# A change to a kernel

A Trainium2 kernel in raw Bass. Each change is traced through the code before it is run; then its result is given, and at the end why.

## The inputs

From the reference program:

~~~python
D_MODEL = 1024
BATCH = 1
SEQ = 512
DEPTH = 2
N_MIXERS = 2
ALPHA = (2 * DEPTH) ** 0.25
BETA = (8 * DEPTH) ** -0.25
LN_EPS = 1e-5
N_A = (DEPTH + 1) // 2
N_B = DEPTH // 2
D_FF = 2816
ML_HEADS = 4
ML_DQK = D_MODEL // (2 * ML_HEADS)
ML_DV = D_MODEL // ML_HEADS
ML_QK = ML_HEADS * ML_DQK
ML_PROJ = 2 * ML_QK + 2 * D_MODEL + 4 * ML_HEADS
CHUNK = 64
HEAD_DIM = 64
N_Q_HEADS = D_MODEL // HEAD_DIM
N_KV_HEADS = 4
GROUP = N_Q_HEADS // N_KV_HEADS
WINDOW = 128
BLOCK = 128
AT_PROJ = (N_Q_HEADS + 2 * N_KV_HEADS) * HEAD_DIM
MASK_VALUE = -1e30
HG_HEADS = 4
HG_DIM = 128
HG_WIDTH = HG_HEADS * HG_DIM
HG_CHUNK = 64
NSA_HEADS = 8
NSA_KV_HEADS = 2
NSA_GROUP = NSA_HEADS // NSA_KV_HEADS
NSA_DIM = 64
NSA_WIDTH = NSA_HEADS * NSA_DIM
NSA_KV_WIDTH = NSA_KV_HEADS * NSA_DIM
CMP_LEN = 32
CMP_STRIDE = 16
CMP_HIDDEN = 256
SLC_LEN = 64
SLC_TOP = 16
SLC_QBLOCK = 32
WINDOW_2 = 512
SWA_QBLOCK = 128
N_BRANCH = 3
MIX_WIDTH = HG_WIDTH + NSA_WIDTH
ROPE_THETA = 10000.0
def setup_inputs(seed=0):
    out = dict(first_inputs(seed))
    for name, value in second_inputs(seed + 1).items():
        if name != "x":
            out[name + "_2"] = value
    return out
def setup_inputs(seed=0):
    import zlib
    import numpy as np
    out = dict(_drawn_inputs(seed))
    spreads = {}
    factors = {'ml_norm_g': 8.0,
     'at_sink': 8.0,
     'hg_lb_logits_2': 8.0,
     'q_gain_2': 7.082,
     'k_gain_2': 7.718,
     'cmp_pe_k_2': 7.852}
    for name, (base, spread) in spreads.items():
        noise = np.random.default_rng([zlib.crc32(name.encode()), seed]).standard_normal(out[name].shape)
        drawn = base * np.exp(spread * noise) if base else spread * noise
        out[name] = __import__('jax').numpy.asarray(drawn.astype(out[name].dtype))
    for name, factor in factors.items():
        out[name] = (out[name] * factor).astype(out[name].dtype)
    return out
~~~

## The kernel

This version passes the check below. Parts that the changes do not touch are left out, as marked.

~~~python
from contextlib import ExitStack
import numpy as np
import concourse.bass as bass
from concourse import mybir
P = 128
T = 512
D = 1024
KD = D // P
FF = 2816
KF = FF // P
ALPHA = 4 ** 0.25
LN_EPS = 1e-5
# ... lines 13 to 21 left out
AX = mybir.AxisListType.X
F32 = mybir.dt.float32
# ... lines 24 to 31 stand in the diff
V_SINK = 16
V_LB = 32
# ... lines 34 to 71 left out
    at, spans = 0, {}
# ... lines 73 to 85 left out
    def up(self, name, *key, by=1):
        self.n[name] = self.n.get(name, 0) + by
        self.value[name, key] = self.n[name]
        return self.sem(name), by
    def also(self, name, *key):
        self.value[name, key] = self.n[name]
    def at(self, name, *key):
        return self.sem(name), self.value[name, key] if self.known else 1
# ... lines 94 to 104 left out
def along(ap, n):
    return ap[:, :, None].broadcast_to([ap.shape[0], ap.shape[1], n])
def blocks(ap, f=P):
    return ap.rearrange("p (i f) -> p i f", f=f)
# ... lines 109 to 117 left out
        self.up, self.at, self.also = self.tally.up, self.tally.at, self.tally.also
        sb = self.sb = lambda name, shape, dt=F32, scope=ctx: scope.enter_context(nc.sbuf_tensor(name, shape, dt))
        self.ps = ctx.enter_context(nc.psum_tensor("ps", [P, 8, 512], F32))
# ... lines 121 to 126 left out
        self.vc = sb("vc", [P, V_N])
        self.res = sb("res", [P, P])
        self.ident = self.res[:, :]
        self.tmps = sb("tmp", [P, 5, T])
        self.tmp = [self.tmps[:, i, :] for i in range(5)]
        self.z = [self.tmps[:, 2 * i:2 * i + 2, :].rearrange("p a n -> p (a n)") for i in range(2)]
        self.rows = sb("rows", [P, 2, D])
# ... lines 134 to 138 left out
    def bank(self, i):
        return self.ps[:, i, :]
# ... lines 141 to 221 left out
class Norm:
    def __init__(self, c, n, kind, by, first, row=None, then=None):
        self.c, self.n, self.kind, self.by, self.row, self.then = c, n, kind, by, row, then
# ... lines 225 to 229 left out
    def bank(self, h, i):
        return self.c.bank(self.banks[h] + i)
# ... lines 232 to 256 left out
        ins = t.matmul(b, xl[:, k, sl], wh, start=False, stop=k == self.k - 1)
# ... lines 258 to 354 left out
    def scale_v(self, v, i):
        c, n = self.c, self.n
        x, st = c.xr[:, i, :], c.st[:, i, :]
        H = lambda ap, h: ap[:, 4 * P * h:4 * P * h + 4 * P]
# ... lines 359 to 433 left out
        a.activation(c.tmp[4], x, SQUARE, accum_out=st[:, 2 * h:2 * h + 1]).then_inc(*c.up("nsq", n, h, i))
# ... lines 435 to 520 left out
        self.c, self.s, self.u0, self.before, self.hh, self.hl = c, s, u0, before, hh, hl
        self.nm = nm.start(u0 + 2 * KF, KF)
    def bank(self, j, i):
        return self.c.bank((2 * j + i) % 4 + (self.before.banks[1] if self.before and j < 2 else 0))
# ... lines 525 to 576 left out
        self.nm = nm.start(u0, KD)
# ... lines 578 to 588 left out
class Mlstm:
# ... lines 590 to 592 left out
        self.c, self.u0, self.before = c, u0, before
        def sb(name, shape):
            return c.sb("m" + name, shape, F32, scope)
        self.q, self.k = [sb(f"q{i}", [P, T]) for i in range(2)], [sb(f"k{i}", [P, T]) for i in range(2)]
        self.v = [sb(f"v{i}", [P, 4, 2 * P]) for i in range(2)]
        self.og, self.hs = sb("o", [P, 8, T]), sb("h", [P, 8, T])
        self.tb = sb("tb", [P, 4 * P])
        self.le, self.ge, self.one, self.mean256 = (self.tb[:, i * P:(i + 1) * P] for i in range(4))
        self.nM, self.nm, self.fx = (sb(f"r{i}", [64, T])[:, :] for i in range(3))
        self.att = sb("at", [P, 4 * 64])
# ... lines 603 to 616 left out
        def put(slot, chunk, *steps):
            chunk += 4 * slot
            place.setdefault(chunk, []).extend(steps)
# ... lines 620 to 653 left out
    def bank(p):
        return p if p < 4 else p % 2
# ... lines 656 to 661 left out
        up, at = c.up, c.at
# ... lines 663 to 724 left out
    def scalar(self, a_):
        c, a = self.c, a_
        up, at = c.up, c.at
        g, f, e1, e2 = c.tmp[0:4]
        for kind, *x in self.steps:
# ... lines 730 to 774 left out
            elif kind == "qk":
                n, i = x
                s, _, (lo, hi) = self.keys(n, i)
                w, bias = self.wt[i % 2], self.att[:, s * 64 + 32 * (n % 2) + n // 2:s * 64 + 32 * (n % 2) + n // 2 + 1]
# ... lines 779 to 812 left out
        up, at = c.up, c.at
# ... lines 814 to 904 left out
        up, at = c.up, c.at
# ... lines 906 to 924 left out
class Window:
    units = 12 + KD
    blocks = [(t, i) for t in range(8) for i in range(4)]
    def __init__(self, c, u0, before, scope):
        self.c, self.u0, self.before = c, u0, before
        def sb(name, shape):
            return c.sb("w" + name, shape, F32, scope)
        self.q, self.k, self.vt = sb("q", [P, 8, T]), sb("k", [P, 2, T]), sb("v", [P, 4, 2 * P])
# ... lines 933 to 942 left out
        up, at = c.up, c.at
        self.before.lead_t(t, self.u0, [c.bank(m) for m in range(4)])
# ... lines 945 to 992 left out
    def scalar(self, a):
        c = self.c
        up, at = c.up, c.at
# ... lines 996 to 1007 left out
        for m in range(n_units + 4):
# ... lines 1009 to 1020 left out
            if 0 <= m - 4:
                n = m - 4
                x, i = self.blocks[n]
                if i == 3:
                    a.wait_ge(*at("wpv", n))
                    a.activation(c.xh[:, x, :], c.bank(6 + x % 2), COPY).then_inc(*up("xh", "w", x))
            if 0 <= m - 3 < n_units:
# ... lines 1028 to 1033 left out
                a.activation(self.pt[n % 2][:, :, 0:w], c.ps[:, 4:6, 0:w], COPY).then_inc(*up("wpt", n))
    def vector(self, v):
        c = self.c
        up, at = c.up, c.at
        v.tensor_scalar(self.nsink[:, :], c.col(V_SINK, 16), -1.0, 1.0, MULT, MULT).then_inc(*up("wns"))
        for p in range(12):
            c.lo(v, self.u0 + p + AHEAD)
            if p in (5, 6):
                v.wait_ge(*at("wturn", "v", p - 5))
                v.tensor_copy(self.vt[:, :, (p - 5) * P:(p - 4) * P], blocks(c.bank(p - 1))).then_inc(*up("wvt", p - 5))
# ... lines 1044 to 1047 left out
        for m in range(n_units + 4):
            if m < n_units:
# ... lines 1050 to 1064 left out
                v.tensor_reduce(sm[:, 0:2], s[:, :, 0:w], AX, MAX, negate=True).then_inc(*up("wmax", n))
# ... lines 1066 to 1068 left out
                v.tensor_tensor(sm[:, 4:6], sm[:, 0:2], c.col(V_SINK + 2 * x, 2), ADD).then_inc(*up("wmax", n, "es"))
            if 0 <= m - 1 < n_units:
# ... lines 1071 to 1073 left out
                v.tensor_tensor(sm[:, 2:4], sm[:, 2:4], sm[:, 4:6], ADD).then_inc(*up("winv", n, "sum"))
                v.wait_ge(*at("winv", n, "sum"))
                v.reciprocal(sm[:, 2:4], sm[:, 2:4]).then_inc(*up("winv", n))
# ... lines 1077 to 1084 left out
        up, at = c.up, c.at
# ... lines 1086 to 1106 left out
class Nsa:
    slots = "KV ck Q H0 cv gt hq0 hf0 HIa hq1 hf1 H1 hq2 hf2 HIb hq3 hf3 HGa HGb".split()
    chunks = {"KV": 1, "Q": 16, "HIa": 8, "HIb": 8, "HGa": 8, "HGb": 8}
    count = {"KV": 4, "Q": 4, "H0": 4, "H1": 4, "HIa": 2, "HIb": 2, "HGa": 2, "HGb": 2}
    banks_of = {"KV": (0, 1, 2, 3), "ck": (4,), "Q": (6, 7, 0, 1), "H0": (5,), "cv": (4,), "gt": (5,), "hq0": (6,), "hf0": (0,),
                "HIa": (1, 0), "hq1": (1,), "hf1": (0,), "H1": (1,), "hq2": (0,), "hf2": (1,), "HIb": (0, 1), "hq3": (0,),
                "hf3": (1,), "HGa": (0, 1), "HGb": (0, 1)}
# ... lines 1114 to 1120 stand in the diff
        self.c, self.l, self.u0, self.before, self.after = c, l, u0, before, after
        early = ExitStack()
        def sb(name, shape, dt=F32, scope=scope):
            return c.sb(f"{name}{l}", shape, dt, scope)
        def ring(name, n, shape, scope=scope):
            return [c.sb(f"{name}{l}{i}", shape, F32, scope) for i in range(n)]
        self.q, self.k, self.v = sb("nq", [P, 4, T]), sb("nk", [P, 2, T]), sb("nv", [P, 4, 2 * P])
# ... lines 1128 to 1134 stand in the diff
        self.ss, self.lbs, self.hgain = sb("hss", [P, 16]), sb("hlb", [P, 32]), sb("hgn", [P, P])
        self.htb = sb("htb", [P, 6 * 32])
        self.pp, self.pt = ring("np", 2, [P, 2, T]), sb("nt", [P, 2, T])
        self.xxh, self.xxl = sb("nxh", [P, 16, 62], F32R), sb("nxl", [P, 16, 62], F32R)
        self.ch, self.hid, self.mats = sb("nch", [62, 2, 2 * P]), sb("nh", [P, 2, 2, 32]), sb("nm", [P, 2, 160])
        self.kct = sb("nkt", [64, P])
        self.pc, self.pct = sb("npc", [P, 4, 64]), sb("npt", [64, T])
# ... lines 1142 to 1153 left out
        self.slot = {name: p for p, name in enumerate(self.slots)}
# ... lines 1155 to 1160 left out
    def turned(self, name, i):
        return 5 if name == "KV" else self.banks_of[name][i]
    def use(self, kind, *a):
        l, x = self.l, lambda name, *k: ("n" + name, self.l, *k)
# ... lines 1165 to 1174 stand in the diff
            done = {"lv": x("lk", *a), "bp": x("bk", *a), "val": ("hsq", l, a[0]), "hz": ("xl", f"n{l}", 4 + a[0])}[kind]
            return [(self.ring[(kind, *a)], done)]
        if kind == "turn":
            return [(5, x("tok"))]
        if kind in ("cs", "ct", "cp"):
            return [(7, {"cs": x("cm", a[0], "mask"), "ct": x("cpt", a[0]), "cp": x("cc", a[0])}[kind])]
        if kind == "h1":
            return [(7, x("hid", a[0]))]
# ... lines 1183 to 1195 left out
    def order(self, chunks):
        place, at, end = {}, self.first, lambda name: self.first[name] + self.chunks.get(name, 4)
# ... lines 1198 to 1209 stand in the diff
        put(38, ("h2", 0))
        put(41, ("hTc",))
        put(end("H1") + 1, ("h1", 1))
        put(end("H1") + 2, ("h2", 1))
        put(end("gt") + 2, ("turn",))
        for h, s in enumerate(self.level_start):
# ... lines 1216 to 1224 left out
        for m in range(32):
# ... lines 1226 to 1229 left out
            if i == 3:
# ... lines 1231 to 1233 left out
                if n % 2:
                    put(s + 2 * m + 4, ("xa", n // 2), turn=1)
        for x, (a, b, d) in enumerate(self.compressed_at):
            put(a, ("cs", x))
            put(b, ("ct", x))
            put(d, ("cp", x))
            put(max(d + 1, s + 2 * (8 * x + 7) + 5), ("xb", x))
        out = []
# ... lines 1242 to 1252 stand in the diff
        s.wait_ge(*c.at(*after))
        s.dma_start(self.gain[:, :, :, :], c.gain[l, :, 0:512].rearrange("p (a b n) -> p a b n", a=2, b=4)).then_inc(*c.up("ngain", l, by=16))
# ... lines 1255 to 1269 left out
        for b, before in self.banks.get(("hz", h), ()):
# ... lines 1271 to 1284 left out
    def tensor(self, t):
        c, l = self.c, self.l
        up, at = c.up, c.at
        for step in self.steps:
            kind, *a = step
            waits = [before for b, before in self.banks.get(step, ()) if before and step != ("mm", 0, 0)]
            later = waits[1:] if kind == "mm" and len(self.banks_of[self.slots[a[0]]]) == 2 else []
# ... lines 1292 to 1294 left out
            if kind == "mm":
# ... lines 1296 to 1324 left out
                elif name[0] == "H":
                    if q == 0:
                        t.wait_ge(*at("nxx", l, int(name[1])))
# ... lines 1328 to 1337 left out
            elif kind == "hT":
                name, i = a
# ... lines 1340 to 1350 stand in the diff
            elif kind == "h2":
                ch, = a
                t.wait_ge(*at("nmats", l))
                t.wait_ge(*at("nhid", l, ch))
                w2 = self.mats[:, ch, 32:160].rearrange("p (h f) -> p h f", h=2)
                for i in range(2):
                    ins = t.matmul(c.bank(7)[0:64, 0:64], self.hid[:, i, :, :].rearrange("p g n -> p (g n)"), w2[:, i, :], start=i == 0, stop=i == 1)
                ins.then_inc(*up("nh2", l, ch))
            elif kind == "hTc":
                t.wait_ge(*at("nhn", l, "kc", "sum"))
                t.transpose(c.bank(7)[:, 0:64], self.kct[:, :], c.ident[0:64, 0:64]).then_inc(*up("nturn", l, "kc"))
            elif kind == "turn":
                t.wait_ge(*at("nev", l, self.slot["gt"]))
                for i in range(4):
                    ins = t.transpose(c.bank(5)[:, i * 32:(i + 1) * 32], self.ao[0:32, i * P:(i + 1) * P], c.ident[0:32, 0:32])
                ins.then_inc(*up("nturn", l, "gt"))
            elif kind == "lv":
# ... lines 1368 to 1374 stand in the diff
                k, q = self.kq[h % 2][:, 0:T], self.kq[h % 2][:, T:2 * T]
                if half >= 32:
# ... lines 1377 to 1385 left out
            elif kind == "bp":
# ... lines 1387 to 1389 left out
                Q = lambda j: self.kq[h % 2][:, T + j * P:T + (j + 1) * P]
# ... lines 1391 to 1394 left out
            elif kind == "val":
# ... lines 1396 to 1398 left out
                for i in range(2):
                    t.wait_ge(*at("nbk", l, h, i))
                    t.wait_ge(*at("nevd" if i else "nev", l, self.slot["HIa" if h < 2 else "HIb"], i))
# ... lines 1402 to 1409 left out
            elif kind == "S":
# ... lines 1411 to 1413 left out
                t.wait_ge(*at("nfm", l, "Q", i))
# ... lines 1415 to 1436 left out
            elif kind == "rt":
# ... lines 1438 to 1446 stand in the diff
                if x == 0:
# ... lines 1448 to 1457 left out
            elif kind == "cp":
                x, = a
                if x == 0:
                    t.wait_ge(*at("ncm", l, "vc"))
                t.wait_ge(*at("ncpt", l, x))
                t.matmul(c.bank(7), self.vcm[:, :], self.pct[:, :], start=True, stop=True).then_inc(*up("ncp", l, x))
    def scalar(self, a):
        c, l = self.c, self.l
        up, at = c.up, c.at
        eps = c.col(V_EPS + 1)
        a.wait_ge(*at("nlb", l, "d"))
        a.activation(self.lbs[:, 4:12], self.lbs[:, 4:12], EXP).then_inc(*up("nlbx", l))
        for step in self.steps:
# ... lines 1471 to 1477 left out
            elif kind == "evac":
# ... lines 1479 to 1483 left out
                if name[:2] in ("HI", "HG"):
                    half = 2 * P * (name[2] == "b")
                    a.wait_ge(*at("nhalf", l, p))
                    if name[:2] == "HI":
                        a.activation(self.hv[:, 0:2, half:half + 2 * P], blocks(b, 2 * P), COPY).then_inc(*up("nev", l, p, 0))
# ... lines 1489 to 1491 left out
                    for i in range(2):
                        if i:
                            a.wait_ge(*at("gemm", "unit", last))
                        a.activation(self.kq[h % 2][:, T * i:T * i + T], c.bank(self.banks_of[name][i]), SILU).then_inc(*up("nev", l, p, i))
                    continue
                a.wait_ge(*at("gemm", "unit", last))
                if name[0] == "h":
                    h = int(name[2])
# ... lines 1500 to 1528 stand in the diff
                dst = (self.k if name == "KV" else self.q)[:, 0:n, i * P:(i + 1) * P]
                a.wait_ge(*at("nhT", l, name, i))
                a.activation(dst, blocks(c.bank(self.turned(name, i))[:, 0:n * P]), COPY,
                             scale=1.0 if name == "KV" else 0.125).then_inc(*up("nfm", l, name, i))
            elif kind == "cmp":
                ch, = x
                a.wait_ge(*at("nxa", l, ch))
                if ch:
                    a.wait_ge(*at("gemm", "unit", self.unit["H0"] + 3))
                a.activation(self.xxh[:, :, :], self.xx, COPY).then_inc(*up("nxh", l, ch))
            elif kind == "h1":
                ch, = x
                a.wait_ge(*at("nturn", l, "H", ch))
                if ch:
                    a.wait_ge(*at("nh2", l, 0))
# ... lines 1544 to 1553 stand in the diff
                a.activation(s, s, SQRT, bias=eps[0:64, :], scale=1.0 / 64).then_inc(*up("hsd", l, "kc"))
            elif kind == "hTc":
                a.wait_ge(*at("nturn", l, "kc"))
                a.activation(self.kc2[:, :], c.bank(7)[:, 0:64], COPY).then_inc(*up("nkc2", l))
            elif kind == "bp":
                h, i = x
                a.wait_ge(*at("nlp", l, h, 8 + i))
                a.wait_ge(*(at("nval", l, h - 1) if h else at("nturn", l, "gt")))
                a.activation(self.ao[:, 384 * i:384 * i + 384], c.bank(self.ring[step])[:, 0:384], COPY).then_inc(*up("nbk", l, h, i))
            elif kind == "val":
# ... lines 1564 to 1566 left out
                if h == 0:
                    a.wait_ge(*at("nhn", l, "kc", "sum"))
                    a.wait_ge(*at("nhn", l, "Q", 3, "sum"))
                else:
                    a.wait_ge(*at("nss", l, h - 1))
                a.activation(self.ho[:, h, :], b, COPY).then_inc(*up("nvo", l, h))
                a.activation(c.tmp[4], b, SQUARE).then_inc(*up("hsq", l, h))
            elif kind == "hr":
# ... lines 1575 to 1577 left out
                a.activation(s, s, SQRT, bias=eps, scale=1.0 / P).then_inc(*up("hsd", l, lo))
            elif kind == "S":
# ... lines 1580 to 1584 left out
                a.wait_ge(*at("nmx", l, m))
                for g in range(2):
                    a.activation(p[:, g, 0:w], c.bank(2 + g)[:, 0:w], EXP, bias=self.top[:, n % 2, i, g:g + 1],
                                 accum_out=self.sums[:, n % 2, i, g:g + 1]).then_inc(*up("nex", l, m, g))
            elif kind == "T":
# ... lines 1590 to 1594 left out
                a.activation(self.pt[:, 0, 0:w], c.bank(2)[:, 0:w], COPY).then_inc(*up("npt0", l, m))
            elif kind == "cs":
                i, = x
                p = self.pc[:, :, :].rearrange("p i (g n) -> p (i g) n", g=2)[:, :, 0:31]
                a.wait_ge(*at("ncm", l, i, "less"))
                a.activation(p, p, EXP).then_inc(*up("ncx", l, i))
            elif kind == "ct":
# ... lines 1602 to 1605 left out
                a.activation(self.pct[:, :], c.bank(7)[0:64, :], COPY).then_inc(*up("ncpt", l, i))
            elif kind == "cp":
                i, = x
                a.wait_ge(*at("ncp", l, i))
                a.wait_ge(*(at("nxb", l, i - 1) if i else at("nhT", l, "Q", 3)))
                a.activation(c.tmp[2], c.bank(7), COPY).then_inc(*up("ncc", l, i))
            elif kind == "rt":
                n, = x
                a.wait_ge(*at("nrt", l, n))
                a.wait_ge(*(at("no", l, n - 1) if n else at("nhn", l, "Q", 3, "sum")))
                a.activation(c.tmp[3], c.bank(7), COPY).then_inc(*up("nrr", l, n))
            elif kind == "store":
                k, = x
                if k == 0:
                    a.wait_ge(*at("gemm", "unit", self.unit["HGb"] + 1))
                a.wait_ge(*(at("nxb", l, k) if k < 4 else at("nhz", l, k - 4)))
# ... lines 1622 to 1633 stand in the diff
        cs = [self.lbs[:, 4 * i:4 * i + 4] for i in range(8)]
        l0, l1 = c.col(V_LB, 4), c.col(V_LB + 4, 4)
        v.tensor_tensor(cs[0], l0, l1, MAX).then_inc(*up("nlb", l, "a"))
        v.wait_ge(*at("nlb", l, "a"))
        v.tensor_tensor(cs[1], l0, cs[0], SUB)
        v.tensor_tensor(cs[2], l1, cs[0], SUB).then_inc(*up("nlb", l, "d"))
        v.memset(self.hid[:, :, :, 31:32], 0.0)
# ... lines 1641 to 1643 left out
        for i in range(2):
            v.memset(self.ad[i][:, :], 0.0).then_inc(*up("nlb", l, "ad"))
        v.wait_ge(*at("nlbx", l))
        v.tensor_tensor(cs[3], cs[1], cs[2], ADD).then_inc(*up("nlb", l, "s"))
        v.wait_ge(*at("nlb", l, "s"))
        v.reciprocal(cs[3], cs[3]).then_inc(*up("nlb", l, "r"))
        v.wait_ge(*at("nlb", l, "r"))
        v.tensor_tensor(cs[4], cs[1], cs[3], MULT)
        v.tensor_tensor(cs[5], cs[2], cs[3], MULT).then_inc(*up("nlb", l, "p"))
        v.wait_ge(*at("nlb", l, "p"))
        v.tensor_tensor(cs[5], cs[4], cs[5], ADD).then_inc(*up("nlb", l, "c"))
# ... lines 1655 to 1661 stand in the diff
                u = self.unit_begins(*x)
                if u is not None:
# ... lines 1664 to 1669 stand in the diff
                f = self.decay[h % 2][:, 0:T]
                v.wait_ge(*at("nlb", l, "1-lb"))
                v.wait_ge(*at("nev", l, p))
                v.tensor_scalar(f, f, cs[7][:, h:h + 1], cs[6][:, h:h + 1], MULT, ADD).then_inc(*up("nhf", l, h, "f"))
# ... lines 1674 to 1685 stand in the diff
                ch, = x
                b = c.bank(7)
                if ch:
                    v.wait_ge(*at("nh2", l, 1))
                    for g in range(2):
                        r = slice(32 * g, 32 * g + 31)
# ... lines 1692 to 1698 stand in the diff
                v.tensor_scalar(n, b[0:64, 0:64], s, None, MULT).then_inc(*up("nhn", l, "kc", "n"))
                v.wait_ge(*at("nhn", l, "kc", "n"))
                v.tensor_tensor(o1, n, self.rc[:, 0, :], MULT)
                v.tensor_tensor(o2[:, 0:32], n[:, 32:64], self.rc[:, 1, 0:32], MULT)
                v.tensor_tensor(o2[:, 32:64], n[:, 0:32], self.rc[:, 1, 32:64], MULT).then_inc(*up("nhn", l, "kc", "rot"))
                v.wait_ge(*at("nhn", l, "kc", "rot"))
                for g in range(2):
                    r = slice(32 * g, 32 * g + 31)
                    ins = v.tensor_tensor(self.kct[r, 64 * g:64 * g + 64], o1[r, :], o2[r, :], ADD)
                ins.then_inc(*up("nhn", l, "kc", "sum"))
            elif kind == "lv":
                self.level(v, *x)
            elif kind == "val":
                h, = x
                v.wait_ge(*at("hsq", l, h))
                v.tensor_reduce(self.ss[:, 4 * h:4 * h + 4], blocks(c.tmp[4]), AX, ADD).then_inc(*up("nss", l, h))
            elif kind == "hr":
                lo, hi = x
                s = self.ss[:, 4 * lo:4 * hi]
                v.wait_ge(*at("hsd", l, lo))
                v.reciprocal(s, s).then_inc(*up("nho", l, lo, "inv"))
                v.wait_ge(*at("nho", l, lo, "inv"))
# ... lines 1721 to 1727 left out
            elif kind == "hy":
                h, = x
                p = self.slot["HGa" if h < 2 else "HGb"]
                o, sg = blocks(self.ho[:, h, :]), self.kq[h // 2][:, 0:2 * T].rearrange("p (i f) -> p i f", f=2 * P)
                v.wait_ge(*at("nho", l, h))
                for i in range(2):
                    v.wait_ge(*at("nev", l, p, i))
# ... lines 1735 to 1741 stand in the diff
                v.wait_ge(*at("nev", l, self.slot["ckcv"[2 * ch:2 * ch + 2]]))
                if ch:
                    v.wait_ge(*at("nxx", l, 0))
                for g in range(2):
                    r = slice(64 * g, 64 * g + 64)
                    src = self.cc[r, ch, :].rearrange("p (n c) -> p c n", c=16)
                    pos = self.mats[r, ch, 0:32]
# ... lines 1749 to 1752 left out
                ins.then_inc(*up("nxa", l, ch))
            elif kind == "cmp":
                ch, = x
                v.wait_ge(*at("nxh", l, ch))
                v.tensor_tensor(self.xxl[:, :, :], self.xx, f32(self.xxh[:, :, :]), SUB).then_inc(*up("nxx", l, ch))
            elif kind == "S":
# ... lines 1759 to 1764 left out
                v.tensor_tensor(b, b, over(self.diag, 2), ADD).then_inc(*up("nmk", l, m))
                v.wait_ge(*at("nmk", l, m))
                v.tensor_reduce(self.top[:, n % 2, i, :], c.ps[:, 2:4, 0:(i + 1) * P], AX, MAX, negate=True).then_inc(*up("nmx", l, m))
# ... lines 1768 to 1772 left out
                    v.wait_ge(*at("nPV", l, m - 1))
                v.tensor_copy(self.pt[:, 1, 0:w], c.bank(3)[:, 0:w]).then_inc(*up("npt1", l, m))
# ... lines 1775 to 1788 stand in the diff
                v.wait_ge(*at("nrr", l, n))
                if n >= 2:
                    v.wait_ge(*at("nta", l, n // 2 - 1))
                v.tensor_tensor(c.tmp[n % 2], c.bank(4), c.tmp[3], MULT).then_inc(*up("no", l, n))
            elif kind == "cs":
                self.compressed(v, *x)
            elif kind == "store":
# ... lines 1796 to 1805 left out
    def level(self, v, h, m):
        c, l = self.c, self.l
        up, at = c.up, c.at
        kq, half, d = self.kq[h % 2], self.halves[m], self.decay[h % 2]
# ... lines 1810 to 1822 left out
        if m == 7:
# ... lines 1824 to 1828 left out
            v.tensor_scalar(kq[:, T:T + P], kq[:, T + 3 * P:T + 4 * P], d[:, o + 2:o + 3], None, MULT).then_inc(*up("nbx", l, h))
# ... lines 1830 to 1839 left out
        else:
            for r in range(0, P, 2 * half):
                ins = v.tensor_copy(ad[r:r + half, :, r + half:r + 2 * half], blocks(b)[r:r + half, :, r + half:r + 2 * half])
            ins.then_inc(*up("nlk", l, h, m))
        if m == 5:
# ... lines 1845 to 1847 left out
            for r in range(0, P, 32):
                ins = v.tensor_copy(ad[r:r + 32, :, r:r + 32], near[r:r + 32, :, :])
# ... lines 1850 to 1863 stand in the diff
        else:
            four = lambda y: y
# ... lines 1866 to 1880 stand in the diff
        v.tensor_tensor(four(o2)[..., hi], four(xn)[..., lo], trig(1, hi), MULT).then_inc(*e("rot"))
        v.wait_ge(*at("nhn", l, name, i, "rot"))
        v.tensor_tensor(o1, o1, o2, ADD).then_inc(*e("sum"))
    def compressed(self, v, x):
        c, l = self.c, self.l
        up, at = c.up, c.at
        e = lambda what: (*up("ncm", l, x, what),)
        eight = lambda y: blocks(y, 32)[:, :, 0:31]
# ... lines 1889 to 1895 left out
        v.tensor_tensor(p3, eight(c.bank(7)[:, 0:2 * P]), eight(self.cneg), ADD).then_inc(*e("mask"))
        v.wait_ge(*at("ncm", l, x, "mask"))
        v.tensor_reduce(m, p3, AX, MAX, negate=True).then_inc(*e("max"))
        v.wait_ge(*at("ncm", l, x, "max"))
        v.tensor_tensor(p3, p3, along(m, 31), ADD).then_inc(*e("less"))
        v.wait_ge(*at("ncx", l, x))
        v.tensor_reduce(s, p3, AX, ADD).then_inc(*e("sum"))
        v.wait_ge(*at("ncm", l, x, "sum"))
        v.reciprocal(s, s).then_inc(*e("inv"))
        v.wait_ge(*at("ncm", l, x, "inv"))
        s2 = s.rearrange("p (i g) -> p i g", g=2)
        v.tensor_tensor(s2, s2, self.gt[:, :, 3 * x::12], MULT).then_inc(*e("gate"))
        v.wait_ge(*at("ncm", l, x, "gate"))
        v.tensor_tensor(p3, p3, along(s, 31), MULT).then_inc(*e("part"))
        v.wait_ge(*at("ncm", l, x, "part"))
        v.tensor_tensor(p3, p3, eight(self.cone), MULT).then_inc(*e("p"))
    def gpsimd(self, g):
        c, l = self.c, self.l
        up, at = c.up, c.at
        g.wait_ge(*at("ngain", l))
        for w in range(2):
            for i in range(4):
                g.tensor_tensor(self.rk[:, w, i, :, :], self.gain[:, w, 1:3, :], over(self.trig[:, w, i, :], 2), MULT)
            g.tensor_tensor(self.rc[:, w, :], self.gain[0:64, w, 3, :], self.ctrig[:, w, :], MULT)
# ... lines 1920 to 1926 stand in the diff
                g.tensor_tensor(self.q[:, i, :], c.tmp[0], c.tmp[1], ADD).then_inc(*up("nta", l, i))
            elif kind == "xb":
# ... lines 1929 to 1931 left out
                g.tensor_tensor(self.q[:, i, :], self.q[:, i, :], c.tmp[2], ADD).then_inc(*up("nxb", l, i))
def build(nc, xin, xtin, wst, vec, row, tab, mats_in, gain, out, plan):
    with ExitStack() as ctx:
# ... lines 1935 to 1938 left out
        u, n, ffns, nm, rows, tables, after = 0, 0, 0, None, {}, {}, None
        for step in plan:
            kind, args = step[0], step[1:]
            before = nm
            if kind[:3] == "ffn":
                if kind == "ffn_ln":
                    nm = Norm(c, n, "ln", 0.5 / ALPHA, 4, args[0], args[1] if len(args) > 1 else None)
                elif kind == "ffn_rms":
                    nm = Norm(c, n, "rms", 1.0, 4, args[0])
                else:
                    nm = Norm(c, n, None, 1.0, 4)
# ... lines 1950 to 1953 left out
            else:
                with ExitStack() as scope:
# ... lines 1956 to 1959 left out
                    else:
                        mixer, ver = Nsa(c, args[0], u, before, after, scope), f"n{args[0]}"
                tables[u + 3] = mixer, after
                stages.append(mixer)
                u += mixer.units - KD
# ... lines 1965 to 1971 stand in the diff
            start.tensor(t)
# ... lines 1973 to 1988 left out
        def sync_program(s):
# ... lines 1990 to 1997 left out
            for h in range(2):
                for i in range(4):
                    s.wait_ge(*c.at("copied", h, i))
                    sl = slice(i * P, i * P + P)
                    s.dma_start(outs[:, 4 * h:4 * h + 4, sl], blocks(c.stored(h, i))).then_inc(*c.up("stored", by=16))
            s.wait_ge(*c.at("stored"))
        nothing = Nothing()
# ... lines 2005 to 2043 left out
def stream(inp, plan):
# ... lines 2045 to 2049 left out
    for step in plan:
# ... lines 2051 to 2053 left out
        elif step[0] in ("ffn_rms", "ffn_end"):
# ... lines 2055 to 2070 left out
        elif step[0] == "nsa":
            l = step[1]
            w = inp["w_in_2"][l]
            gate = np.full(P, -1)
# ... lines 2075 to 2083 left out
            rows = np.concatenate([512 + order, np.arange(512)])
# ... lines 2085 to 2089 left out
    def put(at, a):
        a = np.asarray(a).reshape(-1, P)
        v[:, at:at + a.shape[0]] = a.T
    v[:, V_EPS] = LN_EPS / ALPHA ** 2
    v[:, V_EPS + 1] = RMS_EPS
    for q, at in enumerate((0, 64, 32, 96)):
# ... lines 2096 to 2129 left out
def kernel(**inputs):
# ... lines 2131 to 2137 left out
    args = [nc.dram_tensor(k, a.shape, _mybir.dt.float32, kind="ExternalInput").ap() for k, a in arrays.items()]
    args.append(nc.dram_tensor("out_0", [D, T], _mybir.dt.float32, kind="ExternalOutput").ap())
# ... lines 2140 to 2142 left out
~~~

## The check

Each version is built for the chip and then run in the instruction-level simulator with its race detector on. The run must end, and the outputs must be finite and agree with the reference within bounds. A version can fail by a data race, a semaphore race, a deadlock, NaN or inf, wrong values, a read of memory that it has not written, or a refusal by the build. The simulator fills memory that was never written with NaN and refuses most reads of bytes that still belong to an earlier tile.

## Change 1, to the kernel above

~~~diff
--- before.py
+++ after.py
@@ -24,8 +24,8 @@
 F32R = mybir.dt.float32r
 U32 = mybir.dt.uint32
 ADD, SUB, MULT, MAX, MIN = ALU.add, ALU.subtract, ALU.mult, ALU.max, ALU.min
-EXP, SQUARE, SQRT, COPY, IDENT, SILU, SIGM, LN, ABS = (
-    ACT.Exp, ACT.Square, ACT.Sqrt, ACT.Copy, ACT.Identity, ACT.Silu, ACT.Sigmoid, ACT.Ln, ACT.Abs)
+EXP, SQUARE, SQRT, COPY, IDENT, SILU, SIGM, LN, ABS, TANH = (
+    ACT.Exp, ACT.Square, ACT.Sqrt, ACT.Copy, ACT.Identity, ACT.Silu, ACT.Sigmoid, ACT.Ln, ACT.Abs, ACT.Tanh)
 V_EPS = 0
 V_GB = 4
 V_MNG = 8
@@ -1114,7 +1114,7 @@
     units = 35 + KD
     halves = (0, 1, 2, 4, 8, 16, 32, 64)
     decay_at = {1: 0, 2: 512, 4: 768, 8: 896, 16: 960, 32: 992, 64: 1008, 128: 1016}
-    level_start = (43, 59, 71, 87)
+    level_start = (43, 61, 73, 87)
     first_score = 32
     compressed_at = ((45, 47, 65), (60, 67, 69), (71, 73, 77), (85, 87, 91))
     def __init__(self, c, l, u0, before, after, scope):
@@ -1128,7 +1128,7 @@
         self.tb, self.kc2, self.vcm = sb("ntb", [P, 5 * P]), sb("nkc", [P, 64]), sb("nvc", [64, P])
         self.diag, self.cneg, self.cone = self.tb[:, 0:P], self.tb[:, P:3 * P], self.tb[:, 3 * P:]
         self.gt, self.st1 = sb("ng", [P, 4, 24]), sb("ns", [P, 64])
-        self.top, self.sums, self.rs = sb("nmx", [P, 2, 4, 2]), sb("nsu", [P, 2, 4, 2]), sb("nrs", [P, 2, 4, 2])
+        self.top, self.sums, self.rs = sb("nmx", [P, 2, 4, 2]), sb("nsu", [P, 2, 4, 2]), c.rows[:, 0, 0:T]
         self.kq, self.decay = ring("hkq", 2, [P, 2 * T + P]), ring("hd", 2, [P, 1024])
         self.hv, self.near = sb("hv", [P, 4, T]), sb("hn", [P, 4, 32])
         self.ad, self.ao = ring("had", 2, [P, T]), sb("hao", [P, 6 * P])
@@ -1165,10 +1165,10 @@
         if kind == "mm" and a[1] == 0:
             name = self.slots[a[0]]
             if name in ("KV", "Q"):
-                return [(b, x("hn", name, i, "n")) for i, b in enumerate(self.banks_of[name])]
+                return [(b, x("hn", name, i, "n") if name == "Q" else x("vt", i)) for i, b in enumerate(self.banks_of[name])]
             if len(self.banks_of[name]) == 2:
                 return [(b, x("evd" if i and name[:2] == "HI" else "ev", a[0], i)) for i, b in enumerate(self.banks_of[name])]
-            return [(self.banks_of[name][0], x("ev", a[0]))]
+            return [(self.banks_of[name][0], x("evd" if name[:2] in ("hq", "H0", "H1") else "ev", a[0]))]
         if kind == "hT":
             return [(self.turned(*a), x("fm", *a))]
         if kind in ("lv", "bp", "val", "hz"):
@@ -1198,12 +1198,16 @@
         def put(chunk, *steps, turn=5):
             place.setdefault(chunk, []).extend((turn, step) for step in steps)
         for i in range(4):
-            put(1 + 2 * i, ("hn", "KV", i))
-            put(4 + 2 * i, ("hT", "KV", i))
-            put(21 + 2 * i, ("hn", "Q", i))
-            put(25 + 3 * i, ("hT", "Q", i))
-        put(9, ("ca", 0))
-        put(11, ("cmp", 0))
+            put(1, ("hs", "KV", i))
+            put(2 + 2 * i, ("hn", "KV", i), ("vc", i))
+            put(5 + 2 * i, ("hT", "KV", i))
+            put(21, ("hs", "Q", i))
+            put(22 + 2 * i, ("hn", "Q", i))
+            put(25 + 2 * i, ("hT", "Q", i))
+        put(1, ("hv", "KV"))
+        put(21, ("hv", "Q"))
+        put(10, ("ca", 0))
+        put(12, ("cmp", 0))
         put(34, ("ca", 1))
         put(40, ("cmp", 1))
         put(36, ("h1", 0))
@@ -1242,11 +1246,11 @@
         for p, name in enumerate(self.slots):
             for q in range(self.chunks.get(name, 4)):
                 out.append(("mm", p, q))
+                if q == self.chunks.get(name, 4) - 1 and name != "HGb":
+                    out.append(("evac", p))
                 out += [step for _, step in sorted(place.pop(at[name] + q, []), key=lambda x: x[0])]
-            if name != "HGb":
-                out.append(("evac", p))
         out += [step for k in sorted(place) for _, step in sorted(place[k], key=lambda x: x[0])] + [("hz", 0), ("hz", 1)]
-        out += [("store", k) for k in range(4)] + [("evac", self.slot["HGb"]), ("ahead",), ("hy", 2), ("hy", 3)]
+        out += [("evac", self.slot["HGb"])] + [("store", k) for k in range(4)] + [("ahead",), ("hy", 2), ("hy", 3)]
         return out + [("store", k) for k in range(4, KD)]
     def tables(self, s, after):
         c, l = self.c, self.l
@@ -1340,11 +1344,11 @@
                 b = c.bank(self.turned(name, i))
                 t.wait_ge(*at("nhn", l, name, i, "sum"))
                 for j in range(2 if name == "KV" else 4):
-                    ins = t.transpose(b[:, j * P:(j + 1) * P], c.tmp[2][:, j * P:(j + 1) * P], c.ident)
+                    ins = t.transpose(b[:, j * P:(j + 1) * P], self.rotated(i)[:, j * P:(j + 1) * P], c.ident)
                 ins.then_inc(*up("nhT", l, name, i))
             elif kind == "h1":
                 ch, = a
-                t.wait_ge(*at("nev", l, self.slot[f"H{ch}"]))
+                t.wait_ge(*at("nevd", l, self.slot[f"H{ch}"]))
                 for i in range(2):
                     ins = t.transpose(c.bank(7)[:, 64 * i:64 * i + 62], self.ch[:, ch, i * P:(i + 1) * P], c.ident[0:62, 0:62])
                 ins.then_inc(*up("nturn", l, "H", ch))
@@ -1368,7 +1372,7 @@
                 h, m = a
                 half, b = self.halves[m], c.bank(self.ring[step])
                 if m == 0:
-                    t.wait_ge(*at("nev", l, self.slot[f"hq{h}"]))
+                    t.wait_ge(*at("nevd", l, self.slot[f"hq{h}"]))
                     t.wait_ge(*at("nhf", l, h, "k"))
                 else:
                     t.wait_ge(*at("nup", l, h, m - 1))
@@ -1438,9 +1442,7 @@
                 n, = a
                 t.wait_ge(*at("nrs", l, n))
                 for i in range(4):
-                    for g in range(2):
-                        ins = t.matmul(c.bank(7)[64 * g:64 * g + 64, i * P:(i + 1) * P],
-                                       self.rs[:, n % 2, i, g:g + 1].broadcast_to([P, 64]), c.ident, start=True, stop=True)
+                    ins = t.transpose(c.bank(7)[:, i * P:(i + 1) * P], self.rs[:, i * P:(i + 1) * P], c.ident)
                 ins.then_inc(*up("nrt", l, n))
             elif kind == "cs":
                 x, = a
@@ -1500,29 +1502,35 @@
                     if h >= 2:
                         a.wait_ge(*(at("nlp", l, h - 2, 9) if name[1] == "q" else at("nbx", l, h - 2)))
                     if name[1] == "q":
-                        ins = a.activation(self.kq[h % 2][:, T:2 * T], b, SILU)
+                        ins = a.activation(self.kq[h % 2][:, T:2 * T], b, TANH, scale=0.5)
                     else:
-                        ins = a.activation(self.decay[h % 2][:, 0:T], b, SIGM)
+                        ins = a.activation(self.decay[h % 2][:, 0:T], b, TANH, scale=0.5)
                 elif name[0] == "c":
                     ins = a.activation(self.cc[:, "kv".index(name[1]), :], b, COPY)
                 elif name[0] == "H":
-                    ins = a.activation(self.ch[:, int(name[1]), :], b[0:62, 0:2 * P], SILU)
+                    ins = a.activation(self.ch[:, int(name[1]), :], b[0:62, 0:2 * P], TANH, scale=0.5)
                 else:
-                    ins = a.activation(self.ao[0:32, 0:T], b[0:32, :], SIGM)
+                    ins = a.activation(self.ao[0:32, 0:T], b[0:32, :], TANH, scale=0.5)
                 ins.then_inc(*up("nev", l, p))
-            elif kind == "hn":
+            elif kind == "hs":
                 name, i = x
                 n = 2 * P if name == "KV" else T
                 b = c.bank(self.banks_of[name][i])
                 a.wait_ge(*at("gemm", "unit", self.unit[name] + 3))
-                if name == "KV":
-                    a.activation(self.v[:, i, :], b[:, 2 * P:T], COPY).then_inc(*up("nvt", l, i))
-                if (name, i) >= ("KV", 2) or name == "Q":
-                    a.wait_ge(*at("nhn", l, *self.chain(name, i, 2), "sq"))
+                if i >= 2:
+                    a.wait_ge(*at("nhn", l, name, i - 2, "sq"))
+                elif name == "Q":
+                    a.wait_ge(*at("nhT", l, "KV", 3))
                 a.activation(c.tmp[(0, 4)[i % 2]][:, 0:n], b[:, 0:n], SQUARE).then_inc(*up("nsq", l, name, i))
-                a.wait_ge(*at("nhn", l, name, i, "sq"))
-                s = self.stat(i)[:, 0:n // 64]
-                a.activation(s, s, SQRT, bias=eps, scale=1.0 / 64).then_inc(*up("hsd", l, name, i))
+            elif kind == "hv":
+                name, = x
+                s = self.stat(name)
+                a.wait_ge(*at("nhn", l, name, 3, "sq"))
+                a.activation(s, s, SQRT, bias=eps, scale=1.0 / 64).then_inc(*up("hsd", l, name))
+            elif kind == "vc":
+                i, = x
+                a.wait_ge(*at("nhn", l, "KV", i, "n"))
+                a.activation(self.v[:, i, :], c.bank(self.banks_of["KV"][i])[:, 2 * P:T], COPY).then_inc(*up("nvt", l, i))
             elif kind == "hT":
                 name, i = x
                 n = 2 if name == "KV" else 4
@@ -1544,10 +1552,10 @@
                 else:
                     a.wait_ge(*at("nlb", l, "ad"))
                 for g in range(2):
-                    ins = a.activation(self.hid[:, :, g, 0:31], c.bank(7)[:, 0:P].rearrange("p (h f) -> p h f", h=2)[:, :, 31 * g:31 * g + 31], COPY)
+                    ins = a.activation(self.hid[:, :, g, 0:31], c.bank(7)[:, 0:P].rearrange("p (h f) -> p h f", h=2)[:, :, 31 * g:31 * g + 31], COPY, scale=0.5)
                 ins.then_inc(*up("nhid", l, ch))
             elif kind == "h2" and x[0] == 0:
-                s = self.stat(0)[0:64, 8:9]
+                s = self.st1[0:64, 56:57]
                 a.wait_ge(*at("nh2", l, 0))
                 a.activation(self.pct[:, 0:64], c.bank(7)[0:64, 0:64], SQUARE, accum_out=s).then_inc(*up("nsq", l, "kc"))
                 a.wait_ge(*at("nsq", l, "kc"))
@@ -1622,12 +1630,8 @@
                 a.activation(c.xh[:, k, :], self.result(k), COPY).then_inc(*up("xh", f"n{l}", k))
     def result(self, k):
         return self.q[:, k, :] if k < 4 else self.c.bank(self.ring["hz", k - 4])
-    def stat(self, i):
-        return self.st1[:, 16 * (i % 2):16 * (i % 2) + 16]
-    @staticmethod
-    def chain(name, i, back):
-        n = (0 if name == "KV" else 4) + i - back
-        return ("KV", n) if n < 4 else ("Q", n - 4)
+    def stat(self, name):
+        return self.st1[:, 0:16] if name == "KV" else self.st1[:, 0:32]
     def vector(self, v):
         c, l = self.c, self.l
         up, at = c.up, c.at
@@ -1655,7 +1659,9 @@
         v.wait_ge(*at("nlb", l, "c"))
         v.tensor_tensor(cs[6], cs[4 + l], cs[4], SUB).then_inc(*up("nlb", l, "lb"))
         v.wait_ge(*at("nlb", l, "lb"))
-        v.tensor_scalar(cs[7], cs[6], -1.0, 1.0, MULT, ADD).then_inc(*up("nlb", l, "1-lb"))
+        v.tensor_scalar(cs[7], cs[6], -0.5, 0.5, MULT, ADD).then_inc(*up("nlb", l, "less"))
+        v.wait_ge(*at("nlb", l, "less"))
+        v.tensor_scalar(cs[6], cs[6], 0.5, 0.5, MULT, ADD).then_inc(*up("nlb", l, "1-lb"))
         for step in self.steps:
             kind, *x = step
             if kind == "mm":
@@ -1664,6 +1670,13 @@
                     c.lo(v, u + AHEAD)
             elif kind == "ahead":
                 c.lo(v, self.unit["HGb"] + 4)
+            elif kind == "evac" and self.slots[x[0]][:2] in ("hq", "H0", "H1"):
+                p, = x
+                name = self.slots[p]
+                b = c.bank(self.banks_of[name][0])
+                o, b = (self.kq[int(name[2]) % 2][:, T:2 * T], b) if name[0] == "h" else (self.ch[:, int(name[1]), :], b[0:62, 0:2 * P])
+                v.wait_ge(*at("nev", l, p))
+                v.scalar_tensor_tensor(out=o, in0=o, scalar=1.0, in1=b, op0=ADD, op1=MULT).then_inc(*up("nevd", l, p))
             elif kind == "evac" and self.slots[x[0]][:2] == "hf":
                 p, = x
                 h = int(self.slots[p][2])
@@ -1674,12 +1687,22 @@
                 v.wait_ge(*at("nhf", l, h, "f"))
                 if h >= 2:
                     v.wait_ge(*at("nlp", l, h - 2, 9))
-                v.tensor_scalar(self.kq[h % 2][:, 0:T], f, -1.0, 1.0, MULT, ADD).then_inc(*up("nhf", l, h, "k"))
+                v.tensor_scalar(self.kq[h % 2][:, 0:T], f, -0.5, 0.5, MULT, ADD).then_inc(*up("nhf", l, h, "k"))
             elif kind == "evac" and self.slots[x[0]][:2] == "HI":
                 p, = x
                 half = 2 * P * (self.slots[p][2] == "b")
                 v.wait_ge(*at("gemm", "unit", self.unit[self.slots[p]] + 1))
                 v.tensor_copy(self.hv[:, 2:4, half:half + 2 * P], blocks(c.bank(self.banks_of[self.slots[p]][1]), 2 * P)).then_inc(*up("nevd", l, p, 1))
+            elif kind == "hs":
+                name, i = x
+                n = 4 if name == "KV" else 8
+                v.wait_ge(*at("nsq", l, name, i))
+                v.tensor_reduce(self.st1[:, n * i:n * i + n], c.tmp[(0, 4)[i % 2]][:, 0:64 * n].rearrange("p (h d) -> p h d", d=64), AX,
+                                ADD).then_inc(*up("nhn", l, name, i, "sq"))
+            elif kind == "hv":
+                name, = x
+                v.wait_ge(*at("hsd", l, name))
+                v.reciprocal(self.stat(name), self.stat(name)).then_inc(*up("nhn", l, name, "inv"))
             elif kind == "hn":
                 self.head_norm(v, *x)
             elif kind == "h2":
@@ -1692,7 +1715,7 @@
                         ins = v.tensor_copy(self.vcm[r, 64 * g:64 * g + 64], b[r, 0:64])
                     ins.then_inc(*up("ncm", l, "vc"))
                     continue
-                s, n, o1, o2 = self.stat(0)[0:64, 8:9], self.pct[:, 64:128], self.pct[:, 128:192], self.pct[:, 192:256]
+                s, n, o1, o2 = self.st1[0:64, 56:57], self.pct[:, 64:128], self.pct[:, 128:192], self.pct[:, 192:256]
                 v.wait_ge(*at("hsd", l, "kc"))
                 v.reciprocal(s, s).then_inc(*up("nhn", l, "kc", "inv"))
                 v.wait_ge(*at("nhn", l, "kc", "inv"))
@@ -1735,7 +1758,7 @@
                 v.tensor_tensor(o, o, sg[:, :, h % 2 * P:h % 2 * P + P], MULT).then_inc(*up("nhy", l, h))
             elif kind == "turn":
                 v.wait_ge(*at("nturn", l, "gt"))
-                v.tensor_copy(self.gt[:, :, :], c.bank(5)[:, 0:P].rearrange("p (i f) -> p i f", f=32)[:, :, 0:24]).then_inc(*up("ntok", l))
+                v.tensor_scalar(self.gt[:, :, :], c.bank(5)[:, 0:P].rearrange("p (i f) -> p i f", f=32)[:, :, 0:24], 0.5, 0.5, MULT, ADD).then_inc(*up("ntok", l))
             elif kind == "ca":
                 ch, = x
                 v.wait_ge(*at("nmats", l))
@@ -1775,14 +1798,14 @@
             elif kind == "rs":
                 n, = x
                 gate = 3 * (n // 2) + 1 + n % 2
-                r = self.rs[:, n % 2, :, :]
+                r = self.sums[:, n % 2, :, :]
                 for g in range(2):
                     v.wait_ge(*at("nex", l, 4 * n + 3, g))
                 if n == 0:
                     v.wait_ge(*at("ntok", l))
-                v.reciprocal(r, self.sums[:, n % 2, :, :]).then_inc(*up("nrs", l, n, "inv"))
-                v.wait_ge(*at("nrs", l, n, "inv"))
-                v.tensor_tensor(r, r, self.gt[:, :, gate::12], MULT).then_inc(*up("nrs", l, n))
+                v.reciprocal(r, r).then_inc(*up("ninv", l, n, "inv"))
+                v.wait_ge(*at("ninv", l, n, "inv"))
+                v.tensor_tensor(r, r, self.gt[:, :, gate::12], MULT).then_inc(*up("ninv", l, n))
             elif kind == "o":
                 n, = x
                 v.wait_ge(*at("nPV", l, 4 * n + 3))
@@ -1850,14 +1873,16 @@
             ins.then_inc(*up("nlk", l, h, "near"))
         if half < 64:
             self.decays(v, h, 2 * half)
+    def rotated(self, i):
+        return self.c.tmp[(2, 0)[i % 2]]
     def head_norm(self, v, name, i):
         c, l = self.c, self.l
         up, at = c.up, c.at
         e = lambda what: (*up("nhn", l, name, i, what),)
         n = 4 if name == "KV" else 8
         heads = lambda y: y[:, 0:64 * n].rearrange("p (h d) -> p h d", d=64)
-        b, s = heads(c.bank(self.banks_of[name][i])), self.stat(i)[:, 0:n]
-        sq, xn, o1, o2 = heads(c.tmp[(0, 4)[i % 2]]), heads(c.tmp[1]), heads(c.tmp[2]), heads(c.tmp[3])
+        b, s = heads(c.bank(self.banks_of[name][i])), self.st1[:, n * i:n * i + n]
+        xn, o1, o2 = heads(c.tmp[1]), heads(self.rotated(i)), heads(c.tmp[3])
         if name == "KV":
             four = lambda y: y.rearrange("p (b g) d -> p b g d", b=2)
             trig = lambda w, d: self.rk[:, w, i, :, d][:, :, None, :].broadcast_to([P, 2, 2, len(range(64)[d])])
@@ -1866,15 +1891,14 @@
             trig = lambda w, d: over(self.rq[:, w, i, d], 8)
         if name == "KV" and i == 0:
             v.wait_ge(*at("nrope", l))
-        v.wait_ge(*at("nsq", l, name, i))
-        v.tensor_reduce(s, sq, AX, ADD).then_inc(*e("sq"))
-        v.wait_ge(*at("hsd", l, name, i))
-        v.reciprocal(s, s).then_inc(*e("inv"))
-        v.wait_ge(*at("nhn", l, name, i, "inv"))
+        if i == 0:
+            v.wait_ge(*at("nhn", l, name, "inv"))
         v.tensor_tensor(xn, b, along(s, 64), MULT).then_inc(*e("n"))
         v.wait_ge(*at("nhn", l, name, i, "n"))
-        if (name, i) != ("KV", 0):
-            v.wait_ge(*at("nhT", l, *self.chain(name, i, 1)))
+        if i >= 2:
+            v.wait_ge(*at("nhT", l, name, i - 2))
+        elif i:
+            v.wait_ge(*at("nhn", l, name, 3, "sq"))
         lo, hi = slice(0, 32), slice(32, 64)
         v.tensor_tensor(four(o1), four(xn), trig(0, slice(0, 64)), MULT)
         v.tensor_tensor(four(o2)[..., lo], four(xn)[..., hi], trig(1, lo), MULT)
@@ -1920,7 +1944,12 @@
             ins = g.tensor_tensor(self.rq[:, w, :, :], over(self.gain[:, w, 0, :], 4), self.trig[:, w, :, :], MULT)
         ins.then_inc(*up("nrope", l))
         for kind, *x in self.steps:
-            if kind == "xa":
+            if kind == "rs":
+                n, = x
+                g.wait_ge(*at("ninv", l, n))
+                g.wait_ge(*(at("nrt", l, n - 1) if n else at("nxx", l, 1)))
+                g.tensor_copy(blocks(self.rs, 64), along(self.sums[:, n % 2, :, :].rearrange("p i g -> p (i g)"), 64)).then_inc(*up("nrs", l, n))
+            elif kind == "xa":
                 i, = x
                 g.wait_ge(*at("no", l, 2 * i + 1))
                 g.wait_ge(*at("ncs", l, i))
@@ -1965,7 +1994,7 @@
                 nm = Norm(c, n, "rms", 1.0, 0, args[1]) if kind == "nsa" else Norm(c, n, "ln", 1.0 / ALPHA, 0, args[0])
                 stages.append(OutProj(c, u, ver, nm, mixer))
                 u += KD
-            rows[u - 3] = nm, ("nxx", args[0], 1) if kind == "nsa" else None
+            rows[u - 3] = nm, ("nrt", args[0], 7) if kind == "nsa" else None
             n += 1
         assert u == c.n_units, (u, c.n_units)
         def tensor_program(t):
~~~

### Trace

1. Hunks in order.
 - `TANH` is added. `level_start` becomes (43, 61, 73, 87).
 - `self.rs` becomes `c.rows[:, 0, 0:T]`, no longer its own tile.
 - `use`: a KV bank is released by `nvt`, and the hq, H0 and H1 banks by `nevd`.
 - `order`: `hs`, `hv`, `hn` and `vc` are separate steps. Evacuations precede the other steps of their last chunk. HGb's evacuation precedes the stores.
 - Tensor: `hT` reads `rotated(i)`; `h1` and `lv` wait on `nevd`; `rt` becomes four transposes.
 - Scalar: SILU and SIGM evacuations become TANH of half the input; `hs`, `hv`, `vc`; `hid` copied with 0.5; kc statistic at `st1[0:64, 56:57]`.
 - Vector: new constants in cs[6] and cs[7], a fused evacuation for hq/H0/H1, `hs`/`hv`, gates by 0.5 and 0.5, `rs` in place on `sums`, `head_norm` with tmp[2] and tmp[0] in turn.
 - GpSimd: broadcasts `sums` into `rs`. The row load waits on `nrt` 7.

2. Algebra of the gates. With t = tanh(x/2), sigmoid is 0.5 + 0.5t and silu is 0.5·x·(1+t). The forget value should be lb + (1-lb)(0.5 + 0.5t), that is (0.5 + 0.5lb) + (0.5 - 0.5lb)t. cs[7] is `-0.5, 0.5` on lb and cs[6] is `0.5, 0.5`; f uses cs[7] as multiplier and cs[6] as addend. This matches. cs[6] is rewritten in place only after the wait on `"less"`, and readers wait on `"1-lb"`.

3. Is a factor of 2 left in q? `scalar_tensor_tensor` gives (t+1)·x, twice silu. k is now `f * -0.5 + 0.5`, half of 1-f. Every visible use pairs one q with one k, and the scalings by decay are linear, so the factors cancel. For H0 and H1 the hidden copy carries `scale=0.5`. Gates get `0.5, 0.5` at `turn`. These close.

4. The new vector instruction has one PSUM input (`b`) and one SBUF input (`o`), and an SBUF output. The Trainium skill's PSUM page permits VectorE at most one tensor input from PSUM. For H0 all operands start at partition 0. It waits on `nev`, so it follows ScalarE's read of the same bank, and the bank goes back to TensorE by `nevd`. `lv` at m = 0 and `h1` wait on `nevd`. All increments of `nevd` come from VectorE in program order, those of HI included.

5. Slot positions: KV 0, ck 1-4, Q 5-20, H0 21-24, cv 25-28, gt 29-32, hq0 33-36, hf0 37-40, HIa 41-48, hq1 49-52, hf1 53-56, H1 57-60, hq2 61-64, hf2 65-68, HIb 69-76, hq3 77-80. Chunk 1 holds hs 0..3, then hv. ScalarE squares into tmp[0], tmp[4], then tmp[0] after sq 0 and tmp[4] after sq 1. The statistics go to `st1[:, 4i:4i+4]`. `hv` waits on sq 3, takes the root of 16 columns, and VectorE inverts them. For Q the range is 32 columns, 8 a tile. The kc column 56 lies outside both.

6. Head rotations. hn 0 writes tmp[2]; hn 1 writes tmp[0] after sq 3, so the squares there have been read. hn 2 waits on `nhT` 0 and hn 3 on `nhT` 1. For Q, `hs` 0 and 1 wait on `nhT` KV 3, so tmp[0] is free; `hn` Q 0 waits on `inv`, which follows from that same wait, so tmp[2] is free too. tmp[1] and tmp[3] are reused after waits on later counts of `nhn`. That closes the temporaries inside the norm.

7. Later users of tmp[0]. `o` 0 writes tmp[0], which hT Q 3 now reads. `o` waits on `nPV` of m = 3, behind scores that need `nfm` Q 3, which waits on that transpose. `cp` 0 writes tmp[2] after `nhT` Q 3. `val` 0 writes tmp[4] after `nhn` Q 3 sum, later than the last square's read.

8. Release of KV banks: `vc` i waits on `nhn` KV i "n", so `nvt` covers VectorE's read as well. Q's first matmul at chunk 5 needs `nvt` 0 and 1, from chunks 2 and 4, and neither needs a later transpose. `hn` Q 2 at chunk 26 needs hT Q 0 at 25; `hn` Q 3 at 28 needs hT Q 1 at 27. No cycle appears. ScalarE's copy of bank i meets VectorE only on other banks.

9. `rs` shape. `blocks(self.rs, 64)` is [P, 8, 64] and `along(...)` of (i g) is [P, 8, 64]. Transposing columns i·128 puts group g on partitions 64g to 64g+63, as the removed matmuls did. GpSimd touches only SBUF here.

10. Is `sums` overwritten too early? GpSimd reads it after `ninv` n. ScalarE writes that half again at m = 4(n+2), chunk s + 8n + 16. `xa`, which needs `o`, sits at s + 2m + 4 with m = 4n+3, hence chunk s + 8n + 10 for odd n. So scalar `rt` n, which waits on `nrt` n and so on GpSimd, comes first. `rs` itself is rewritten only after `nrt` n-1.

11. The rows buffer. The first write waits on `nxx` 1. The old row-load wait on `nxx` 1 indicates that `xx` lives there, and `nxx` 1 follows both of its readers. The load now waits on `nrt` 7, the last `rs` reader. It stands at unit u-3 inside the output projection, so no weights of the mixer are queued behind it.

12. Can the wait on `nxx` 1 close a cycle? `nxx` 1 needs scalar `cmp` 1 at chunk 40. `rs` 0 follows m = 3 at chunk 38. If scalar `rt` 0 stood before `cmp` 1 in the list, ScalarE would wait on `nrt` 0, TensorE on `nrs` 0, GpSimd on `nxx` 1, and VectorE on `nxh` 1, which ScalarE has yet to issue. `rt` at chunk 41 or later, or behind `cmp` in chunk 40, has no cycle. The lines placing `rs`, `rt` and `o` are left out, so this stays open; what is visible is only that `o` comes no later than about +4.

13. Evacuation before the last chunk's steps: hq2's at 64 needs `nlp` 0, 9 of levels begun at 43; hq3's at 80 needs those begun at 61. The starts of heads 1 and 2 are still 12 apart, the gap to 87 is 14, and the first gap is 18. No gap between heads is tighter than the old 12. HGb's evacuation needs only matmuls and levels ahead of it in the list; its waits on `kq` are partly left out.

14. GpSimd order: `xb` falls at 66, 70, 83 and 99, `xa` at 50, 66, 82 and 98. The waits of `xa` and the other visible waits, the one on `nxx` 1 of step 12 apart, name steps at earlier positions, so inserting `rs` among them adds no further cycle.

15. Weighing. No printed line gives a certain fault. The riskiest new access is the GpSimd write of `c.rows`, closed by `nxx` 1 before it and by `nrt` 7 before the row load. The remaining doubt is the position of `rt` 0 against `cmp` 1, which would be a deadlock. The forecast is a pass, with that reserve.

Verdict before the run: it passes the check (chance of passing: 71 in 100).

### Result

The version passed the check. It also gave the right result on a Trainium2 chip.

## Why change 1 passed

A near version failed with a data race:

~~~text
PsumBankConflict: PSUM bank conflict (core 0): DVE READ(ps) and the earlier Activation READ(ps) both use PSUM bank 0, partitions 0-31, and nothing orders them: the earlier instruction is Activation instruction #904 and engine DVE is only synchronized with Activation instructions through #903.
Prior Instruction I-27673 : ACT Activation out=[dt.float32@nv0_set:[[1024, 128], [1, 256]]] in=[dt.float32@ps_set+256:[[4096, 128], [1, 256]], 0, 1, 0] func=ActivationFunctionType.Copy 
[cut]
~~~

From that version to this one:

~~~diff
--- before.py
+++ after.py
@@ -1166,5 +1166,5 @@
             name = self.slots[a[0]]
             if name in ("KV", "Q"):
-                return [(b, x("hn", name, i, "n")) for i, b in enumerate(self.banks_of[name])]
+                return [(b, x("hn", name, i, "n") if name == "Q" else x("vt", i)) for i, b in enumerate(self.banks_of[name])]
             if len(self.banks_of[name]) == 2:
                 return [(b, x("evd" if i and name[:2] == "HI" else "ev", a[0], i)) for i, b in enumerate(self.banks_of[name])]
@@ -1200,5 +1200,5 @@
         for i in range(4):
             put(1, ("hs", "KV", i))
-            put(2 + 2 * i, ("hn", "KV", i))
+            put(2 + 2 * i, ("hn", "KV", i), ("vc", i))
             put(5 + 2 * i, ("hT", "KV", i))
             put(21, ("hs", "Q", i))
@@ -1528,8 +1528,8 @@
                 a.wait_ge(*at("nhn", l, name, 3, "sq"))
                 a.activation(s, s, SQRT, bias=eps, scale=1.0 / 64).then_inc(*up("hsd", l, name))
-                if name == "KV":
-                    for i in range(4):
-                        ins = a.activation(self.v[:, i, :], c.bank(self.banks_of[name][i])[:, 2 * P:T], COPY)
-                    ins.then_inc(*up("nvt", l))
+            elif kind == "vc":
+                i, = x
+                a.wait_ge(*at("nhn", l, "KV", i, "n"))
+                a.activation(self.v[:, i, :], c.bank(self.banks_of["KV"][i])[:, 2 * P:T], COPY).then_inc(*up("nvt", l, i))
             elif kind == "hT":
                 name, i = x
~~~

The most easily broken place is PSUM bank 0, which holds KV tile 0. VectorE reads its first half in `head_norm`, and ScalarE reads the second half for `self.v`. Disjoint columns do not help: the Trainium skill's PSUM page makes two engines in one bank and quadrant collide, reads against reads included.

In the near version ScalarE issued the four copies straight after the square root that signals `hsd`. The `hsd` wait let VectorE proceed past the square root, but covered no copy. The message fits: `ps_set+256` with 256 columns is the copy for i = 0, and VectorE is synchronized through #903 while the copy is #904. That #903 is the square root, and that the VectorE instruction is the multiply into `xn`, is likely; the message does not print them.

Here `vc` runs `a.wait_ge(*at("nhn", l, "KV", i, "n"))` before each copy, so VectorE's read of bank i has ended. VectorE then moves to bank i+1 while ScalarE copies bank i. The release `x("vt", i)` makes Q's matmuls wait for the copy, and through it for the earlier VectorE read. Leaving the old release beside the new copy was not run.

The trace in hindsight. The forecast was right. Step 8 decided it: it found the wait on "n" before each copy and the release by `nvt`. 

Step 10 rests on left-out lines. Its `xa` bound, s + 8n + 10, covers odd n; for even n the matching `xa` is at s + 8n + 18, after the rewrite at s + 8n + 16, so the unseen place of `rt` must close it. Step 11 inferred from a wait where `xx` lives. Step 12 left open whether `rt` 0 precedes `cmp` 1. Step 13 left some `kq` waits unseen. The pass settles for this build that no deadlock arises and that the race detector found nothing unordered on `sums` or `c.rows`.

To carry over. When a PSUM read is moved or batched on one engine, check which wait orders it against the other engine's reads of the same bank and quadrant, even at disjoint columns, and that the bank's release covers the last reader.
